# A change to a kernel

A Trainium2 kernel in raw Bass. Each change is traced through the code before it is run; then its result is given, and at the end why.

## The inputs

From the reference program:

~~~python
D_MODEL = 1024
BATCH = 1
SEQ = 512
DEPTH = 1
HEAD_DIM = 64
MIX_WIDTH = D_MODEL
ATTN_WIDTH = MIX_WIDTH // 2
FOURIER_WIDTH = MIX_WIDTH - ATTN_WIDTH
N_FOURIER_GROUPS = FOURIER_WIDTH // HEAD_DIM
N_Q_HEADS = ATTN_WIDTH // HEAD_DIM
Q_PER_KV = 4
N_KV_HEADS = N_Q_HEADS // Q_PER_KV
KV_WIDTH = N_KV_HEADS * HEAD_DIM
IN_PROJ_WIDTH = FOURIER_WIDTH + ATTN_WIDTH + 2 * KV_WIDTH
WINDOW = 128
BLOCK = 128
N_BUCKETS = 32
MAX_DISTANCE = 128
N_EXPERTS = 16
CAPACITY_FACTOR = 2
D_EXPERT = 1024
N_ADA = 6
EPS = 1e-6
DEPTH_2 = 2
BLOCK_Q = 128
NORM_EPS = 1e-6
MLA_HEADS = 8
MLA_Q_RANK = 256
MLA_KV_RANK = 128
MLA_NOPE = 64
MLA_ROPE = 32
MLA_V = 64
ROPE_BASE = 10000.0
DIFF_HEADS = 4
DIFF_QK = 64
DIFF_V = 2 * DIFF_QK
DIL_CONFIGS = ((128, 1), (512, 4), (2048, 16))
DIL_GROUPS = len(DIL_CONFIGS)
DIL_HEADS_PER_GROUP = 4
SB_HEADS = 4
D_FF = 2816
CONV_WIDTH = 3
EVEN_IN = sum(EVEN_SPLITS)
EVEN_OUT = MLA_HEADS * MLA_V + DIFF_HEADS * DIFF_V
SB_QKV = SB_HEADS * HEAD_DIM
def setup_inputs(seed=0):
    out = dict(first_inputs(seed))
    for name, value in second_inputs(seed + 1).items():
        if name != "x":
            out[name + "_2"] = value
    return out
def setup_inputs(seed=0):
    import zlib
    import numpy as np
    out = dict(_drawn_inputs(seed))
    spreads = {}
    factors = {'norm_mix_g': 8.0,
     'norm_ffn_g': 5.161,
     'b_fourier': 2.827,
     'q_norm_g': 8.0,
     'k_norm_g': 8.0,
     'sink': 8.0,
     'ev_cq_g_2': 6.716,
     'ev_ckv_g_2': 3.635,
     'ev_lam_k2_2': 34.176,
     'ffn_conv_b_2': 16.749,
     'ev_lam_q1_2': 8.0,
     'ev_lam_k1_2': 8.0,
     'ev_lam_q2_2': 5.296,
     'ev_subln_g_2': 8.0,
     'ev_post_g_2': 6.221,
     'od_pre_g_2': 5.303,
     'od_post_g_2': 6.708,
     'ffn_pre_g_2': 3.275,
     'ffn_post_g_2': 4.685}
    for name, (base, spread) in spreads.items():
        noise = np.random.default_rng([zlib.crc32(name.encode()), seed]).standard_normal(out[name].shape)
        drawn = base * np.exp(spread * noise) if base else spread * noise
        out[name] = __import__('jax').numpy.asarray(drawn.astype(out[name].dtype))
    for name, factor in factors.items():
        out[name] = (out[name] * factor).astype(out[name].dtype)
    return out
~~~

## The kernel

This version passes the check below. Parts that the changes do not touch are left out, as marked.

~~~python
import math
from contextlib import ExitStack
import numpy as np
import concourse.bass as bass
from concourse import mybir
F32 = mybir.dt.float32
ALU = mybir.AluOpType
ACT = mybir.ActivationFunctionType
AX_X = mybir.AxisListType.X
P = 128
S = 512
TT = S // P
D = 1024
DT = D // P
HD = 64
EPS = 1e-6
NEG = -1e30
N_HEADS, KV_HEADS = 8, 2
WIN = 128
N_BUCKETS, MAX_DIST = 32, 128
BIAS_W = 512
# ... lines 22 to 24 left out
DIFF_H, DIFF_V = 4, 128
# ... lines 26 to 28 left out
SB_H = 4
D_FF = 2816
FT = D_FF // P
RING = 8
# ... lines 33 to 53 left out
def shape_constants():
# ... lines 55 to 72 left out
    for g, (w, dil) in enumerate(DILS):
# ... lines 74 to 76 left out
    inv = (f(10000.0) ** (-np.arange(half, dtype=f) / f(half))).astype(f)
    ang = (np.arange(S, dtype=f)[:, None] * inv).astype(f)
# ... lines 79 to 85 left out
    norm = 1 / math.sqrt(S * HD)
    chan[:HD] = np.concatenate([np.cos(a), -np.sin(a)], axis=1) * norm
    table["chan_dft"] = chan.astype(f)
    r = np.arange(BIAS_W) - 255
    hb = N_BUCKETS // 2
# ... lines 91 to 95 left out
    bucket = np.where(r > 0, hb, 0) + np.where(n < me, n, large)
    hot = np.zeros((P, BIAS_W), f)
    hot[bucket, np.arange(BIAS_W)] = 1
    hot[N_BUCKETS] = np.where(n <= WIN, 0, NEG)
    table["bucket"] = hot + rc
# ... lines 101 to 104 left out
    const = np.concatenate(list(table.values()), axis=1)
    a = 2 * np.pi * (np.outer(np.arange(S), np.arange(S)) % S) / S
    dft = np.stack([np.cos(a), np.sin(a)]).astype(f)
    return const, at, dft
def build(nc, t, out, CONST_AT, stop=99):
    VEC = vec_columns()
    with ExitStack() as ctx:
# ... lines 112 to 114 left out
        def sem(name):
            if name not in sems:
                sems[name] = ctx.enter_context(nc.semaphore(name))
            return sems[name]
# ... lines 119 to 121 left out
        const = sb("const", [P, t["const"].shape[1]])
# ... lines 123 to 126 left out
        SQ = 3
        square = sb("square", [P, SQ, S])
        root = sb("root", [P, S])
        rstd = sb("rstd", [P, 2, S])
        normed = rstd
        WORK = 20000
        work = sb("work", [P, WORK])
        bank = [ctx.enter_context(nc.psum_tensor(f"bank{i}", [P, S], F32)) for i in range(8)]
        bias_dram = nc.dram_tensor("bias_rows", (N_HEADS, BIAS_W), F32, kind="Internal").ap()
# ... lines 136 to 141 stand in the diff
        def col(name, i=0):
            return vec[:, VEC[name] + i:VEC[name] + i + 1]
        class Area:
# ... lines 145 to 156 left out
        eps_col = small[:, 0:1]
# ... lines 158 to 169 left out
        x_tok = a.take(TT, D)
# ... lines 171 to 182 left out
        bias1 = a.take(N_HEADS, 3 * P)
        wf = a.take(8 * HD)
        relb = a.take(N_HEADS)
        bias_row = a.take(BIAS_W)
        s1 = a.take(3, 3 * P)
        pt1 = a.take(2, 3 * P)
        bias_up = a.take(N_HEADS, 3 * P)
# ... lines 190 to 257 left out
        def plan_cols(w, c0, n, used, count):
            kt = w.shape[0] // P
# ... lines 260 to 267 left out
        def loaded(eng, g):
            eng.wait_ge(slot_loaded[g % RING], loaded_at[g])
# ... lines 270 to 325 left out
        ev_out = [plan_cols(t["ev_w_out_2"][0], 256 * j, 256, sem("out2_done"), 2 * (j + 1)) for j in range(4)]
# ... lines 327 to 343 left out
        od_out = [plan_cols(t["od_w_out_2"][0], 512 * j, 512, sem("out3_done"), 4 * (j + 1)) for j in range(2)]
# ... lines 345 to 397 left out
        def attention_pe(pe, att, after_scores=None):
            name, units, _, s, pt, sbank, tbank, obank = att
# ... lines 400 to 432 left out
        def attention_act(act, att, before_unit=None):
            name, units, _, s, pt, sbank, tbank, obank = att
            n, u0 = len(units), FIRST_UNIT[name]
            for step in range(n + 2):
                if step < n:
# ... lines 438 to 441 left out
                    if name == "win":
                        h = units[u][4]
                        act.activation(st_sink[:, u % 2:u % 2 + 1], sink_b[:, h:h + 1], ACT.Exp,
                                       bias=st_neg[:, u % 2, 0:1])
                    for r, row in enumerate(units[u][0]):
                        a0, w = row[0][3], sum(x[4] for x in row)
                        e = act.activation(s[:, u % s.shape[1], a0:a0 + w], s[:, u % s.shape[1], a0:a0 + w], ACT.Exp,
                                           bias=st_neg[:, u % 2, r:r + 1], accum_out=st_den[:, u % 2, r:r + 1])
                    e.then_inc(sem("att_exp"), 1)
                if 0 <= step - 1 < n:
# ... lines 452 to 456 left out
                    for j in range(0, nb, 4):
                        w = P * min(4, nb - j)
                        c = act.activation(pt[u % 2][:, P * j:P * j + w], bank[tbank[u % len(tbank)][j // 4]][:, 0:w],
                                           ACT.Copy)
                    c.then_inc(sem("att_pt"), 1)
                if step - 2 >= 0:
                    u = step - 2
                    act.wait_ge(sem("att_pv"), u0 + u + 1)
                    vd = units[u][3]
                    act.activation(units[u][2], bank[obank[u % 2]][0:vd, 0:P], ACT.Copy).then_inc(sem("att_out"), 1)
        def attention_dve(dve, mark, att, before_unit=None):
            name, units, scale, s, pt, sbank, tbank, obank = att
# ... lines 469 to 472 left out
            for step in range(n + 1):
                u, v = step, step - 1
                if step < n:
# ... lines 476 to 481 left out
                    for row in units[u][0]:
                        for _, _, bias, a0, w in row:
                            o = dve.scalar_tensor_tensor(s[:, u % s.shape[1], a0:a0 + w], bank[sbank[u % len(sbank)][b]][:, 0:w],
                                                         scale, bias, ALU.mult, ALU.add)
# ... lines 486 to 488 left out
                    for r, row in enumerate(units[u][0]):
                        a0, w = row[0][3], sum(x[4] for x in row)
# ... lines 491 to 498 left out
                if step < n:
# ... lines 500 to 520 left out
        NORMS = [("mix", 8, 1, 8, 0), ("qk", 5, 5, 5, 0), ("ffn", 8, 1, 8, 0), ("evpre", 8, 1, 8, 0), ("c", 3, 2, 2, 0),
                 ("sub", 4, 4, 4, 0), ("evpost", 8, 1, 0, 8), ("fpre0", 8, 1, 8, 0), ("fpost0", 8, 1, 0, 8),
                 ("odpre", 8, 1, 8, 0), ("odpost", 8, 1, 0, 8), ("fpre1", 8, 1, 8, 0), ("fpost1", 8, 1, 0, 8)]
        BEFORE = {x[0]: tuple(sum(y[c] for y in NORMS[:i]) for c in range(1, 5)) for i, x in enumerate(NORMS)}
        WIDE = [x[0] for x in NORMS if x[0] not in ("qk", "c", "sub")]
        def scaled(name, n=1):
# ... lines 527 to 557 stand in the diff
            dve.reciprocal(rstd[:, n % 2, :], rstd[:, n % 2, :]).then_inc(sem("norm_inverse"), 1)
            dve.wait_ge(sem("norm_inverse"), n0 + n + 1)
            for o, x, g in scale_tiles:
                e = dve.scalar_tensor_tensor(o, x, g, rstd[:, n % 2, :], ALU.mult, ALU.mult)
            e.then_inc(sem("norm_scaled"), 1)
        def wide_square(act, name, k, x):
            s0 = BEFORE[name][0]
            if k >= SQ:
                act.wait_ge(sem("norm_summed"), s0 + k - SQ + 1)
            act.activation(square[:, k % SQ, :], x, ACT.Square).then_inc(sem("norm_squared"), 1)
        def wide_root(act, name):
            s0, n0, _, _ = BEFORE[name]
            act.wait_ge(sem("norm_summed"), s0 + DT)
            act.activation(root[:, :], bank[6][:, :], ACT.Sqrt, scale=1.0 / D, bias=eps_col)\
               .then_inc(sem("norm_root"), 1)
        def wide_sum(pe, name, k):
            s0 = BEFORE[name][0]
            pe.wait_ge(sem("norm_squared"), s0 + k + 1)
            pe.matmul(bank[6][:, :], ones, square[:, k % SQ, :], start=(k == 0), stop=(k == DT - 1))\
              .then_inc(sem("norm_summed"), 1)
        def wide_inverse(dve, name):
            n0 = BEFORE[name][1]
            dve.wait_ge(sem("norm_root"), n0 + 1)
            dve.reciprocal(root[:, :], root[:, :]).then_inc(sem("norm_inverse"), 1)
            dve.wait_ge(sem("norm_inverse"), n0 + 1)
# ... lines 583 to 587 left out
        def add_normed_dve(dve, name, src, gain):
            wide_inverse(dve, name)
            t0 = BEFORE[name][3]
# ... lines 591 to 600 left out
        def norm_x_act(act, name, ready):
            for k in range(DT):
                act.wait_ge(*ready(k))
# ... lines 604 to 608 left out
        def out_norm_act(act, step, name, o):
            for k in range(DT):
                copy_out(act, step, k, 4, o[:, k, :], P, S)
                act.wait_ge(sem(f"{step}_copied"), k + 1)
# ... lines 613 to 627 stand in the diff
                                   stop=(kt == len(st) - 1))
# ... lines 629 to 636 stand in the diff
            return (g, [v[:, k, c0:c0 + n] for k in range(kt)], [src[:, k, :] for k in range(kt)], n, S)
        def tokens(gv, src, i, c0, n):
            g, v = gv
            kt = v.shape[1]
            return (g, [src[:, k, P * i:P * i + P] for k in range(kt)], [v[:, k, c0:c0 + n] for k in range(kt)], P, n)
        def copy_out(eng, name, i, nb, o, m, w, scale=1.0):
            eng.wait_ge(sem(f"{name}_done"), i + 1)
            src = bank[i % nb][0:m, 0:w]
            eng.activation(o, src, ACT.Copy, scale=scale).then_inc(sem(f"{name}_copied"), 1)
        in1_tiles = ([tokens(in_u[j], hT, i, 0, 256) for j in range(2) for i in range(TT)]
                     + [(g, [v[:, k, r, :] for k in range(DT)], [hT[:, k, :] for k in range(DT)], P, S)
                        for g, v in in_q for r in range(2)]
                     + [features(in_kv, hT, 0)] + [tokens(in_kv, hT, i, P, P) for i in range(TT)])
        in1_out = ([(u_tok[:, i, 256 * j:256 * j + 256], P, 256) for j in range(2) for i in range(TT)]
                   + [(q1[:, i, :], P, S) for i in range(4)] + [(k1, P, S)] + [(v1[:, i, :], P, P) for i in range(TT)])
        evin_tiles = ([features(ev_cq, hT, 0), features(ev_cq, hT, P), features(ev_kv, hT, 0), features(ev_kv, hT, 64, 96)]
                      + [features(gv, hT, P * c) for gv in ev_dq + ev_dk for c in range(2)]
                      + [tokens(gv, hT, i, 0, 256) for gv in ev_dv for i in range(TT)])
        evin_out = ([(cq[:, 0, :], P, S), (cq[:, 1, :], P, S), (ckv, P, S), (kr[0:96], 96, S)]
                    + [(dq[:, h, :], P, S) for h in range(4)] + [(dk[:, h, :], P, S) for h in range(4)]
                    + [(dv[:, i, 256 * j:256 * j + 256], P, 256) for j in range(2) for i in range(TT)])
        odin_tiles = ([features(gv, hT, P * c) for gv in od_qk for c in range(2)]
                      + [tokens(gv, hT, i, 0, 256) for gv in od_v for i in range(TT)]
                      + [features(gv, hT, P * c) for gv in od_sqk for c in range(2)]
# ... lines 661 to 666 left out
        def sb_part(v, kt):
            return v[:, SB_COL[kt]:SB_COL[kt] + S - P * kt]
        block = ctx.enter_context(nc.Block())
        def sb_scores_pe(pe, h):
            if h:
                pe.wait_ge(sem("sb_keep"), h)
            for kt in range(TT):
                w = S - P * kt
                pe.matmul(bank[kt][:, 0:w], half(sk3, h)[:, h // 2, P * kt:P * kt + P],
                          half(sq3, h)[:, h // 2, P * kt:S], start=True, stop=True).then_inc(sem("sb_scores"), 1)
        def sb_after_pe(pe, h):
            pe.wait_ge(sem("sb_keep"), h + 1)
            for kt in reversed(range(TT)):
                if kt == 0 and h:
                    pe.wait_ge(sem("sb_out"), h)
                w = S - P * kt
                lk = sb_lk[h % 2]
                mm = pe.matmul(bank[4 + kt][:, 0:w], cst("later_keys"), sb_part(lk, kt), start=True, stop=(kt == TT - 1))
                for k2 in range(kt + 1, TT):
                    mm = pe.matmul(bank[4 + kt][:, P * (k2 - kt):w], ones, sb_part(lk, k2), start=False, stop=(k2 == TT - 1))
                mm.then_inc(sem("sb_after"), 1)
        def sb_values_pe(pe, h):
            pe.wait_ge(sem("sb_weights"), h + 1)
            for kt in range(TT):
                mm = pe.matmul(bank[4][0:HD, P * kt:S], sv3[:, kt, HD * h:HD * h + HD], sb_part(sb_a[h % 2], kt),
                               start=(kt == 0), stop=(kt == TT - 1))
            mm.then_inc(sem("sb_pv"), 1)
        def sb_log_act(act, h):
# ... lines 695 to 697 left out
            for kt in range(TT):
                act.wait_ge(sem("sb_scores"), TT * h + kt + 1)
                act.activation(sb_part(t, kt), bank[kt][:, 0:S - P * kt], ACT.Abs).then_inc(sem("sb_abs"), 1)
            act.wait_ge(sem("sb_abs"), TT * h + TT)
            act.activation(t, t, ACT.Exp, scale=-1.0).then_inc(sem("sb_small"), 1)
            act.wait_ge(sem("sb_small"), h + 1)
            act.activation(t, t, ACT.Ln, bias=1.0).then_inc(sem("sb_log"), 1)
# ... lines 705 to 707 left out
        def sb_out_act(act, h):
            act.wait_ge(sem("sb_pv"), h + 1)
            act.activation(half(ymix, h)[:, 2 + h // 2, :], bank[4][0:HD, :], ACT.Copy).then_inc(sem("sb_out"), 1)
        def sb_keep_dve(dve, link, h):
# ... lines 712 to 715 left out
            for kt in range(TT):
                o = dve.scalar_tensor_tensor(sb_part(lb, kt), bank[kt][:, 0:S - P * kt], 0.0, sb_part(t, kt), ALU.min, ALU.subtract)
            link(o)
            for kt in range(TT):
                o = dve.tensor_tensor(sb_part(lk, kt), sb_part(lb, kt), bank[kt][:, 0:S - P * kt], ALU.subtract)
            link(o)
            for kt in range(TT):
                d = sb_part(lk, kt)[:, 0:P]
                o = dve.tensor_tensor(d, d, cst("strict"), ALU.mult)
            o.then_inc(sem("sb_keep"), 1)
        def sb_sum_dve(dve, h):
            if h >= 2:
                dve.wait_ge(sem("sb_pv"), h - 1)
            for kt in reversed(range(TT)):
                dve.wait_ge(sem("sb_after"), TT * h + TT - kt)
                o = dve.tensor_tensor(sb_part(sb_a[h % 2], kt), bank[4 + kt][:, 0:S - P * kt], sb_part(sb_lb[h % 2], kt), ALU.add)
            o.then_inc(sem("sb_sum"), 1)
        def sb_weights_dve(dve, h):
            dve.wait_ge(sem("sb_exp"), h + 1)
            for kt in range(TT):
                d = sb_part(sb_a[h % 2], kt)[:, 0:P]
                o = dve.tensor_tensor(d, d, cst("strict"), ALU.mult)
# ... lines 738 to 745 stand in the diff
                    _, used, count = slabs[g - RING]
                    sp.wait_ge(used, count)
# ... lines 748 to 755 stand in the diff
                def moe_load(e, w, m):
                    slot = (MOE_0 + m) % RING
                    sp.dma_start(ring[:, slot, :].rearrange("p (k n) -> p k n", k=2), moe_source(e, w))\
                      .then_inc(slot_loaded[slot], 16)
                for m in range(RING):
                    _, used, count = slabs[MOE_0 - RING + m]
                    sp.wait_ge(used, count)
                    moe_load(0, m, m)
                with sp.Fori(0, PAIRS - 1) as i:
                    for s in range(2 * E_SLABS):
                        sp.wait_ge(sem("moe_used"), i * (2 * E_SLABS) + (s + 1))
                        moe_load(i * 2 + (RING + s) // E_SLABS, (RING + s) % E_SLABS, RING + s)
                for s in range(2 * E_SLABS - RING):
                    m = MOE_N - 2 * E_SLABS + RING + s
                    sp.wait_ge(sem("moe_used"), m - RING + 1)
                    moe_load(m // E_SLABS, m % E_SLABS, m)
            if stop >= 7:
                for g in range(MOE_0 + MOE_N, len(slabs)):
                    if stop < 8 and g > ev_out[-1][0]: break
                    if stop < 9 and g > ffn_w[0][1][-1][0]: break
                    if stop < 10 and g > od_out[-1][0]: break
                    load(g)
            for j in range(2):
                sp.wait_ge(sem("y_copied"), 4 * (j + 1))
                sp.dma_start(out[0][:, S * j:S * j + S].rearrange("(i p) d -> p i d", p=P), x_tok[:, :, S * j:S * j + S])\
                  .then_inc(sem("y_stored"), 16)
            sp.wait_ge(sem("y_stored"), 32)
        @block.gpsimd
        def _(pool):
# ... lines 785 to 788 left out
            pool.dma_start(sink_b, t["sink"].to_broadcast([P, N_HEADS])).then_inc(sem("gain_loaded"), 16)
            for i, name in enumerate(("ev_lam_q1_2", "ev_lam_k1_2", "ev_lam_q2_2", "ev_lam_k2_2")):
                pool.dma_start(lam_b[:, i, :], t[name].to_broadcast([P, HD])).then_inc(sem("lam_loaded"), 16)
            if stop >= 2:
# ... lines 793 to 795 left out
                pool.memset(chan_w, 0.0).then_inc(sem("chan_zero"), 1)
                pool.wait_ge(sem("chan_zero"), 1)
                pool.memset(relb[N_BUCKETS:N_BUCKETS + 1], 1.0).then_inc(sem("mask_row"), 1)
# ... lines 799 to 804 stand in the diff
            if stop >= 5:
                pool.wait_ge(sem("out1_done"), DT)
                pool.dma_start(w_rt, t["w_router"][0].rearrange("(k p) e -> p k e", p=P)).then_inc(sem("router_loaded"), 16)
        @block.tensor
        def _(pe):
            pe.wait_ge(sem("const_loaded"), 16)
            pe.wait_ge(sem("vec_loaded"), 16 * sum(len(g) for g in VEC_GROUPS))
            for g, group in enumerate(VEC_GROUPS):
                n = sum(x[1] for x in group)
# ... lines 814 to 816 left out
            pe.wait_ge(sem("x_loaded"), 16)
            for k in range(DT):
                if k >= 4:
                    pe.wait_ge(sem("x_copied"), k - 3)
                for i in range(TT):
                    mm = pe.transpose(bank[2 + k % 4][:, P * i:P * i + P], x_tok[:, i, P * k:P * k + P], ident)
# ... lines 823 to 826 left out
            def ada_slab(m):
                loaded(pe, ada_w[m][0])
# ... lines 829 to 836 left out
                    mm = pe.transpose(bank[ADA_BANK[c]][:, P * q:P * q + 97], mod_row[0:97, c, P * q:P * q + P],
                                      ident[0:97, 0:97])
                mm.then_inc(sem("ada_turned"), 1)
# ... lines 840 to 848 stand in the diff
                for c in range(2):
                    mm = pe.matmul(bank[4 + c][0:HD, :], cd[0:HD, HD * c:HD * c + HD], wf[0:HD, :], start=True, stop=True)
                mm.then_inc(sem("chan_done"), 1)
                for c in range(2):
                    g, v = dft_w[c]
                    loaded(pe, g)
# ... lines 855 to 863 left out
                pe.wait_ge(sem("dft_copied"), 2 * TT)
                for f in range(TT):
                    for c in range(2):
# ... lines 867 to 885 stand in the diff
                ada_turn(1)
                project_pe(pe, "out1", [0, 1, 2, 3],
                           [features(gv, ymix, P * c) for gv in out1_w for c in range(2)])
# ... lines 889 to 915 left out
            if stop >= 6:
# ... lines 917 to 922 left out
                with pe.Fori(0, PAIRS) as i:
# ... lines 924 to 962 left out
                            pe.wait_ge(sem("scattered"), i * DT + (k - 1))
                        pe.matmul(bank[(7, 2)[k % 2]][:, :], y_e[:, P * k:P * k + P], g_T, start=True, stop=True)\
                          .then_inc(sem("scatter_done"), 1)
# ... lines 966 to 973 stand in the diff
                pe.wait_ge(*scaled("c", 2))
                for h in range(MLA_H):
                    if h >= 2:
# ... lines 977 to 981 left out
                    pe.matmul(bank[2 + h % 2][0:96, :], cst("rope_swap")[0:96, 0:96], q_mla[0:96, h, :], start=True, stop=True)\
                      .then_inc(sem("mlaq_done"), 1)
                pe.matmul(bank[4][0:96, :], cst("rope_swap")[0:96, 0:96], kr[0:96, :], start=True, stop=True)\
                  .then_inc(sem("kr_swapped"), 1)
                g, v = ev_ukv
                loaded(pe, g)
                pe.wait_ge(sem("mlaq_roped"), MLA_H)
                vv = v[:, 0, :].rearrange("p (h c) -> p h c", h=MLA_H)
                project_pe(pe, "mlak", [0, 1, 2, 3],
                           [(g, [vv[:, h, 0:NOPE]], [ckv], NOPE, S) for h in range(MLA_H)]
                           + [(g, [ckv[:, P * i:P * i + P]], [vv[:, :, NOPE:NOPE + VD]], P, S) for i in range(TT)])
                pe.wait_ge(sem("mlak_copied"), MLA_H + TT)
                pe.wait_ge(sem("krope_ready"), 1)
                attention_pe(pe, MLA_A)
# ... lines 996 to 1005 stand in the diff
                for j, (g, v) in enumerate(up):
                    loaded(pe, g)
                    for b in range(2):
                        if j >= 3:
                            pe.wait_ge(sem(f"up{i}_conv"), 2 * (j - 3) + b + 1)
                        for k in range(DT):
                            if j == 0 and b == 0:
                                pe.wait_ge(*scaled(f"fpre{i}", k + 1))
# ... lines 1014 to 1016 left out
                for j, (g, v) in enumerate(down):
                    loaded(pe, g)
# ... lines 1019 to 1027 left out
                ffn_pe(0)
            if stop >= 9:
                norm_x_pe(pe, "odpre")
                project_pe(pe, "odin", [0, 1, 2, 3], odin_tiles, ready=lambda k: scaled("odpre", k + 1))
# ... lines 1032 to 1037 stand in the diff
                    if step == -1:
                        sb_scores_pe(pe, 0)
# ... lines 1040 to 1051 stand in the diff
                pe.wait_ge(*added("fpost1", k + 1))
                if k >= 4:
                    pe.wait_ge(sem("y_copied"), k - 3)
# ... lines 1055 to 1058 left out
        def _(act):
            flat = {n: t[n] for n in VEC}
            for g, group in enumerate(VEC_GROUPS):
# ... lines 1062 to 1068 left out
            for g, group in enumerate(VEC_GROUPS):
                n = sum(x[1] for x in group)
                act.wait_ge(sem("vec_turned"), g + 1)
                act.activation(vec[:, P * g:P * g + n], bank[g % 2][:, 0:n], ACT.Copy).then_inc(sem("vec_copied"), 1)
            act.wait_ge(sem("vec_copied"), len(VEC_GROUPS))
            act.activation(silu_c, vec[:, VEC["c"]:VEC["c"] + DT], ACT.Silu).then_inc(sem("silu_c"), 1)
            for k in range(DT):
                act.wait_ge(sem("x_turned"), k + 1)
                act.activation(xT[:, k, :], bank[2 + k % 4][:, :], ACT.Copy).then_inc(sem("x_copied"), 1)
# ... lines 1078 to 1081 left out
            def ada_rows(c):
                act.wait_ge(sem("rest_zero" if c else "rows_zero"), 1)
                act.wait_ge(sem("ada_used"), DT * (c + 1))
                for j in range(TT):
                    r = act.activation(mod_row[32 * j:32 * j + 1, c, :], bank[ADA_BANK[c]][32 * j:32 * j + 1, :], ACT.Copy)
                r.then_inc(sem("ada_row"), 1)
            ada_rows(0)
            for k in range(DT):
                act.wait_ge(*scaled("mix", k + 1))
                act.activation(hT[:, k, :], hT[:, k, :], ACT.Identity, bias=mod[:, k:k + 1]).then_inc(sem("h1_ready"), 1)
# ... lines 1092 to 1100 stand in the diff
                    w = bank[4 + c][0:HD, :].rearrange("p (f b d) -> p f b d", b=2, d=HD)
                    for b in range(2):
                        act.activation(chan_w[HD * b:HD * b + HD, c, :, HD * b:HD * b + HD], w[:, :, b, :], ACT.Copy)\
                           .then_inc(sem("chan_copied"), 1)
                for i in range(2 * TT):
                    act.wait_ge(sem("dft_done"), i + 1)
                    act.activation(seq_dft[:, i // TT, i % TT, :], bank[i % 4][:, :], ACT.Copy).then_inc(sem("dft_copied"), 1)
                for f in range(TT):
                    act.wait_ge(sem("four_done"), f + 1)
# ... lines 1110 to 1126 stand in the diff
                norm_x_act(act, "ffn", lambda k: (sem("out1_copied"), k + 1))
                for k in range(DT):
                    act.wait_ge(*scaled("ffn", k + 1))
                    act.activation(hT[:, k, :], hT[:, k, :], ACT.Identity, bias=mod[:, 24 + k:25 + k]).then_inc(sem("h2_ready"), 1)
                for n in range(2 * TT):
                    act.wait_ge(sem("htok_turned"), n + 1)
                    act.activation(h_tok[:, n // 2, S * (n % 2):S * (n % 2) + S], bank[n % 4][:, :], ACT.Copy)\
# ... lines 1134 to 1137 left out
                act.activation(aff_T[0:N_EXP, :], bank[5][0:N_EXP, :], ACT.Copy).then_inc(sem("affT_copied"), 1)
            if stop >= 6:
                with act.Fori(0, PAIRS) as i:
                    act.wait_ge(sem("gathered"), i + 1)
                    act.activation(x_in[:, 0:4, :].rearrange("p a b -> p (a b)"), bank[0][:, :], ACT.Copy)
                    act.activation(x_in[:, 4:8, :].rearrange("p a b -> p (a b)"), bank[1][:, :], ACT.Copy)\
                       .then_inc(sem("xin_copied"), 1)
                    act.wait_ge(sem("hotg_turned"), i + 1)
                    act.activation(g_T, bank[2][:, :], ACT.Copy).then_inc(sem("gT_copied"), 1)
                    for e in range(2):
# ... lines 1148 to 1150 left out
                        act.activation(act_T.rearrange("p a b -> p (a b)"), bank[5][:, :], ACT.Copy)\
                           .then_inc(sem("actT_copied"), 1)
                        act.wait_ge(sem("moe_used"), i * (2 * E_SLABS) + (E_SLABS * (e + 1)))
                        for c in range(2):
                            act.activation(y_e[HD * e:HD * e + HD, S * c:S * c + S], bank[6][HD * c:HD * c + HD, :], ACT.Copy)\
                               .then_inc(sem("y_copied_e"), 1)
                    act.wait_ge(sem("scatter_done"), i * DT + DT)
            if stop >= 7:
# ... lines 1159 to 1166 stand in the diff
                for h in range(MLA_H):
                    act.wait_ge(sem("mlak_done"), h + 1)
                    act.activation(k_mla[0:NOPE, h, :], bank[h % 4][0:NOPE, :], ACT.Copy).then_inc(sem("mlak_copied"), 1)
                for i in range(TT):
                    act.wait_ge(sem("mlak_done"), MLA_H + i + 1)
                    act.activation(v_mla[:, i, :], bank[(MLA_H + i) % 4][:, :], ACT.Copy).then_inc(sem("mlak_copied"), 1)
# ... lines 1173 to 1179 stand in the diff
                cb, cw = VEC["ffn_conv_b_2"] + 44 * i, VEC["ffn_conv_w_2"] + 132 * i
                for j in range(FT):
                    for b in range(2):
# ... lines 1183 to 1187 left out
                        act.activation(conv[:, j % 2, b, :], bank[2 * (j % 3) + b][:, :], ACT.Identity,
                                       scale=vec[:, cw + 88 + f:cw + 89 + f], bias=vec[:, cb + f:cb + f + 1])\
# ... lines 1190 to 1193 left out
                for n, m in enumerate(DOWN_ORDER):
# ... lines 1195 to 1198 left out
            if stop >= 9:
                norm_x_act(act, "odpre", lambda k: added("fpost0", k + 1))
                sq_at = len(odin_out) - TT - 4
                for i, (o, m, w) in enumerate(odin_out):
# ... lines 1203 to 1208 left out
                for h in range(SB_H):
                    sb_exp_act(act, h)
                    if h + 2 < SB_H:
                        sb_log_act(act, h + 2)
                    sb_out_act(act, h)
                out_norm_act(act, "out3", "odpost", out_odd)
            if stop >= 10:
                ffn_act(1)
            for k in range(DT):
                act.wait_ge(sem("y_turned"), k + 1)
                act.activation(x_tok[:, :, P * k:P * k + P], bank[k % 4][:, :].rearrange("p (i d) -> p i d", i=TT), ACT.Copy)\
                   .then_inc(sem("y_copied"), 1)
        @block.vector
        def _(dve):
# ... lines 1223 to 1229 left out
            dve.memset(eps_col, EPS).then_inc(sem("eps_set"), 1)
# ... lines 1231 to 1245 left out
            def ada_gain(o, scale, g):
                link(dve.scalar_tensor_tensor(o[:, :], mod[:, scale:scale + DT], 1.0, vec[:, VEC[g]:VEC[g] + DT], ALU.add, ALU.mult))
# ... lines 1248 to 1254 left out
            if stop >= 3:
                dve.wait_ge(sem("bias_copied"), N_HEADS)
# ... lines 1257 to 1340 left out
            def ffn_dve(i):
# ... lines 1342 to 1357 left out
                for n, m in enumerate(DOWN_ORDER):
                    dve.wait_ge(sem("norm_squared"), BEFORE[f"fpost{i}"][0] + n + 1)
# ... lines 1360 to 1362 left out
            if stop >= 8:
                dve.wait_ge(*added("evpost"))
# ... lines 1365 to 1385 left out
            if stop >= 10:
                dve.wait_ge(*added("odpost"))
# ... lines 1388 to 1393 left out
def kernel(**inputs):
# ... lines 1395 to 1397 left out
    const, const_at, dft = shape_constants()
# ... lines 1399 to 1406 left out
~~~

## The check

Each version is built for the chip and then run in the instruction-level simulator with its race detector on. The run must end, and the outputs must be finite and agree with the reference within bounds. A version can fail by a data race, a semaphore race, a deadlock, NaN or inf, wrong values, a read of memory that it has not written, or a refusal by the build. The simulator fills memory that was never written with NaN and refuses most reads of bytes that still belong to an earlier tile.

## Change 1, to the kernel above

~~~diff
--- before.py
+++ after.py
@@ -136,6 +136,7 @@
         def cst(name):
             a, w = CONST_AT[name]
             return const[:, a:a + w]
+        FIRST = CONST_AT["head_ones"][0] + P
         ident, ones, head_ones = cst("ident"), cst("ones"), cst("head_ones")
         rel, causal = cst("rel"), cst("causal")
         ymix = hT
@@ -527,31 +528,27 @@
             return sem("norm_scaled"), BEFORE[name][2] + n
         def added(name, k=DT):
             return sem("x_added"), BEFORE[name][3] + k
-        def rms_act(act, name, norms):
+        def rms_square(act, name, norms, n, j):
+            i = sum(len(x[0]) for x in norms[:n]) + j
+            if i >= SQ:
+                act.wait_ge(sem("norm_summed"), BEFORE[name][0] + i - SQ + 1)
+            act.activation(square[:, i % SQ, :], norms[n][0][j], ACT.Square).then_inc(sem("norm_squared"), 1)
+        def rms_root(act, name, norms, n):
+            act.wait_ge(sem("norm_summed"), BEFORE[name][0] + sum(len(x[0]) for x in norms[:n + 1]))
+            if n >= 2:
+                act.wait_ge(*scaled(name, n - 1))
+            act.activation(rstd[:, n % 2, :], bank[6 + n % 2][:, :], ACT.Sqrt, scale=norms[n][2], bias=eps_col)\
+               .then_inc(sem("norm_root"), 1)
+        def rms_sum(pe, name, norms, n):
             s0, n0, _, _ = BEFORE[name]
-            i = 0
-            for n, (srcs, _, inv) in enumerate(norms):
-                for x in srcs:
-                    if i >= SQ:
-                        act.wait_ge(sem("norm_summed"), s0 + i - SQ + 1)
-                    act.activation(square[:, i % SQ, :], x, ACT.Square).then_inc(sem("norm_squared"), 1)
-                    i += 1
-                act.wait_ge(sem("norm_summed"), s0 + i)
-                if n >= 2:
-                    act.wait_ge(*scaled(name, n - 1))
-                act.activation(rstd[:, n % 2, :], bank[6 + n % 2][:, :], ACT.Sqrt, scale=inv, bias=eps_col)\
-                   .then_inc(sem("norm_root"), 1)
-        def rms_pe(pe, name, norms):
-            s0, n0, _, _ = BEFORE[name]
-            i = 0
-            for n, (srcs, m, _) in enumerate(norms):
-                if n >= 2:
-                    pe.wait_ge(sem("norm_root"), n0 + n - 1)
-                for j in range(len(srcs)):
-                    pe.wait_ge(sem("norm_squared"), s0 + i + 1)
-                    pe.matmul(bank[6 + n % 2][:, :], m, square[:, i % SQ, :], start=(j == 0), stop=(j == len(srcs) - 1))\
-                      .then_inc(sem("norm_summed"), 1)
-                    i += 1
+            srcs, m, _ = norms[n]
+            i = sum(len(x[0]) for x in norms[:n])
+            if n >= 2:
+                pe.wait_ge(sem("norm_root"), n0 + n - 1)
+            for j in range(len(srcs)):
+                pe.wait_ge(sem("norm_squared"), s0 + i + j + 1)
+                pe.matmul(bank[6 + n % 2][:, :], m, square[:, (i + j) % SQ, :], start=(j == 0), stop=(j == len(srcs) - 1))\
+                  .then_inc(sem("norm_summed"), 1)
         def rms_dve(dve, name, n, scale_tiles):
             n0 = BEFORE[name][1]
             dve.wait_ge(sem("norm_root"), n0 + n + 1)
@@ -613,15 +610,16 @@
                 wide_square(act, name, k, o[:, k, :])
             wide_root(act, name)
         q1_tiles = [q1[:, i, :] for i in range(4)]
+        QK_AT = 2 * TT
         NORM_QK = [([x], head_ones, 1.0 / HD) for x in q1_tiles + [k1]]
         NORM_C = [([cq[:, 0, :], cq[:, 1, :]], ones, 1.0 / 256), ([ckv], ones, 1.0 / 128)]
         NORM_SUB = [([ymix[:, 4 + h, :]], ones, 1.0 / DIFF_V) for h in range(DIFF_H)]
-        def project_pe(pe, name, banks, tiles, ready=None, norm=None):
+        def project_pe(pe, name, banks, tiles, ready=None, norm=None, after=None, started=0):
             for i, (g, st, mv, m, w) in enumerate(tiles):
                 loaded(pe, g)
                 if i >= len(banks):
                     pe.wait_ge(sem(f"{name}_copied"), i - len(banks) + 1)
-                for kt in range(len(st)):
+                for kt in range(started if i < len(banks) else 0, len(st)):
                     if ready and i == 0:
                         pe.wait_ge(*ready(kt))
                     mm = pe.matmul(bank[banks[i % len(banks)]][0:m, 0:w], st[kt], mv[kt], start=(kt == 0),
@@ -629,8 +627,18 @@
                 mm.then_inc(sem(f"{name}_done"), 1)
                 if norm and i >= 1:
                     wide_sum(pe, norm, i - 1)
+                if after:
+                    after(i)
             if norm:
                 wide_sum(pe, norm, len(tiles) - 1)
+        def start_pe(pe, banks, tiles, kts, after=None):
+            for i, b in enumerate(banks):
+                g, st, mv, m, w = tiles[i]
+                loaded(pe, g)
+                for kt in range(kts):
+                    pe.matmul(bank[b][0:m, 0:w], st[kt], mv[kt], start=(kt == 0), stop=False)
+                if after:
+                    after(i)
         def features(gv, src, c0, n=P):
             g, v = gv
             kt = v.shape[1]
@@ -738,8 +746,7 @@
             o.then_inc(sem("sb_weights"), 1)
         @block.sync
         def _(sp):
-            sp.dma_start(x_tok, t["x"][0].rearrange("(i p) d -> p i d", p=P)).then_inc(sem("x_loaded"), 16)
-            sp.dma_start(const[:, :], t["const"]).then_inc(sem("const_loaded"), 16)
+            sp.dma_start(const[:, 0:FIRST], t["const"][:, 0:FIRST]).then_inc(sem("const_loaded"), 16)
             def load(g):
                 pieces, _, _ = slabs[g]
                 if g >= RING:
@@ -748,8 +755,10 @@
                 for o, i in pieces:
                     sp.dma_start(o, i).then_inc(slot_loaded[g % RING], 16)
             sp.wait_ge(sem("vec_loaded"), 16 * sum(len(g) for g in VEC_GROUPS))
+            sp.dma_start(x_tok, t["x"][0].rearrange("(i p) d -> p i d", p=P)).then_inc(sem("x_loaded"), 16)
             for g in range(RING):
                 load(g)
+            sp.dma_start(const[:, FIRST:], t["const"][:, FIRST:]).then_inc(sem("tables_loaded"), 16)
             for g in range(RING, MOE_0):
                 load(g)
             if stop >= 6:
@@ -799,6 +808,10 @@
                 pool.dma_start(wf[0:HD].rearrange("c (g d) -> c g d", g=8), t["w_fourier"][0].rearrange("g c d -> c g d"))\
                     .then_inc(sem("wf_loaded"), 16)
                 pool.dma_start(relb[0:N_BUCKETS], t["rel_bias"]).then_inc(sem("relb_loaded"), 16)
+                pool.wait_ge(sem("bias_stored"), 16)
+                for h in range(N_HEADS):
+                    pool.dma_start(bias_up[:, h, :], bass.AP(bias_dram.tensor, h * BIAS_W, [[1, P], [1, 3 * P]]))\
+                        .then_inc(sem("bias_loaded"), 16)
                 pool.wait_ge(sem("four_done"), TT)
                 pool.wait_ge(sem("mask_row"), 1)
                 pool.memset(mod_row[:, 1:ADA_C, :], 0.0).then_inc(sem("rest_zero"), 1)
@@ -840,9 +853,24 @@
             for m in range(DT):
                 ada_slab(m)
             ada_turn(0)
-            project_pe(pe, "in1", [0, 1, 2, 3], in1_tiles, ready=lambda k: (sem("h1_ready"), k + 1))
+            def in1_after(i):
+                if i == 0:
+                    pe.wait_ge(sem("tables_loaded"), 16)
+                    pe.wait_ge(sem("relb_loaded"), 16)
+                    pe.wait_ge(sem("mask_row"), 1)
+                    pe.matmul(bank[5][0:N_HEADS, :], relb[0:N_BUCKETS + 1, :], cst("bucket")[0:N_BUCKETS + 1, :], start=True,
+                              stop=True).then_inc(sem("bias_sum"), 1)
+                if QK_AT < i <= QK_AT + len(NORM_QK):
+                    rms_sum(pe, "qk", NORM_QK, i - QK_AT - 1)
+            project_pe(pe, "in1", [0, 1, 2, 3], in1_tiles, ready=lambda k: (sem("h1_ready"), k + 1), after=in1_after)
             if stop >= 2:
-                rms_pe(pe, "qk", NORM_QK)
+                pe.wait_ge(sem("bias_loaded"), 16 * N_HEADS)
+                for h in range(N_HEADS):
+                    if h >= 2:
+                        pe.wait_ge(sem("bias_copied"), h - 1)
+                    pe.matmul(bank[4 + h % 2][:, 0:3 * P], cst("flip"), bias_up[:, h, :], start=True, stop=True)\
+                      .then_inc(sem("bias_flipped"), 1)
+                pe.wait_ge(sem("bias_copied"), N_HEADS)
                 pe.wait_ge(sem("wf_loaded"), 16)
                 pe.wait_ge(sem("in1_copied"), len(in1_tiles))
                 cd = cst("chan_dft")
@@ -867,19 +895,8 @@
                         mm = pe.matmul(bank[f][:, :], chan_w[:, c, f, :], seq_dft[:, c, f, :], start=(c == 0), stop=(c == 1))
                     mm.then_inc(sem("four_done"), 1)
             if stop >= 3:
-                pe.wait_ge(sem("relb_loaded"), 16)
-                pe.wait_ge(sem("mask_row"), 1)
-                pe.matmul(bank[6][0:N_HEADS, :], relb[0:N_BUCKETS + 1, :], cst("bucket")[0:N_BUCKETS + 1, :], start=True,
-                          stop=True).then_inc(sem("bias_sum"), 1)
                 pe.wait_ge(sem("four_copied"), TT)
                 pe.wait_ge(*scaled("qk", 5))
-                pe.wait_ge(sem("bias_loaded"), 16 * N_HEADS)
-                for h in range(N_HEADS):
-                    if h >= 2:
-                        pe.wait_ge(sem("bias_copied"), h - 1)
-                    pe.matmul(bank[6 + h % 2][:, 0:3 * P], cst("flip"), bias_up[:, h, :], start=True, stop=True)\
-                      .then_inc(sem("bias_flipped"), 1)
-                pe.wait_ge(sem("bias_copied"), N_HEADS)
                 attention_pe(pe, WIN_A, lambda u: ada_slab(DT + u // 2) if u % 2 else None)
             if stop >= 4:
                 pe.wait_ge(*att_end("win", "out"))
@@ -966,8 +983,8 @@
                     pe.wait_ge(sem("scattered"), i * DT + DT)
             if stop >= 7:
                 norm_x_pe(pe, "evpre")
-                project_pe(pe, "evin", [0, 1, 2, 3], evin_tiles, ready=lambda k: scaled("evpre", k + 1))
-                rms_pe(pe, "c", NORM_C)
+                project_pe(pe, "evin", [0, 1, 2, 3], evin_tiles, ready=lambda k: scaled("evpre", k + 1),
+                           after=lambda i: rms_sum(pe, "c", NORM_C, i - 2) if i in (2, 3) else None)
                 pe.wait_ge(sem("evin_copied"), len(evin_tiles))
                 g, v = ev_uq
                 loaded(pe, g)
@@ -996,10 +1013,10 @@
                 pe.wait_ge(*att_end("mla", "out"))
                 attention_pe(pe, DIFF_A)
                 pe.wait_ge(*att_end("diff", "out"))
-                rms_pe(pe, "sub", NORM_SUB)
-                pe.wait_ge(*scaled("sub", DIFF_H))
-                project_pe(pe, "out2", [0, 1, 2, 3], [features(gv, ymix, P * c) for gv in ev_out for c in range(2)],
-                           norm="evpost")
+                out2_tiles = [features(gv, ymix, P * c) for gv in ev_out for c in range(2)]
+                start_pe(pe, [0, 1, 2, 3], out2_tiles, 4, lambda i: rms_sum(pe, "sub", NORM_SUB, i))
+                project_pe(pe, "out2", [0, 1, 2, 3], out2_tiles, started=4, norm="evpost",
+                           ready=lambda k: scaled("sub", k - 3))
             def ffn_pe(i):
                 norm_x_pe(pe, f"fpre{i}")
                 up, down = ffn_w[i]
@@ -1032,6 +1049,7 @@
                 pe.wait_ge(sem("odin_copied"), len(odin_tiles))
                 attention_pe(pe, DIL_A)
                 pe.wait_ge(*att_end("dil", "out"))
+                out3_tiles = [features(gv, ymix, P * c) for gv in od_out for c in range(4)]
                 for step in range(-1, SB_H):
                     if step >= 0:
                         sb_after_pe(pe, step)
@@ -1040,12 +1058,12 @@
                         sb_scores_pe(pe, 1)
                     elif step + 2 < SB_H:
                         sb_scores_pe(pe, step + 2)
+                    if step == SB_H - 1:
+                        start_pe(pe, [0, 1, 2, 3], out3_tiles, 2)
                     if step >= 0:
                         sb_values_pe(pe, step)
                 pe.wait_ge(sem("sb_out"), SB_H)
-                project_pe(pe, "out3", [0, 1, 2, 3],
-                           [features(gv, ymix, P * c) for gv in od_out for c in range(4)],
-                           norm="odpost")
+                project_pe(pe, "out3", [0, 1, 2, 3], out3_tiles, started=2, norm="odpost")
             if stop >= 10:
                 ffn_pe(1)
             for k in range(DT):
@@ -1092,9 +1110,20 @@
             act.wait_ge(sem("lam_used"), 1)
             for i, (o, m, w) in enumerate(in1_out):
                 copy_out(act, "in1", i, 4, o, m, w)
+                if i == 0:
+                    act.wait_ge(sem("bias_sum"), 1)
+                    act.activation(bias_row[0:N_HEADS, :], bank[5][0:N_HEADS, :], ACT.Copy).then_inc(sem("bias_row"), 1)
+                    act.wait_ge(sem("bias_row"), 1)
+                    act.dma_start(bias_dram, bias_row[0:N_HEADS]).then_inc(sem("bias_stored"), 16)
+                if QK_AT <= i < QK_AT + len(NORM_QK):
+                    act.wait_ge(sem("in1_copied"), i + 1)
+                    rms_square(act, "qk", NORM_QK, i - QK_AT, 0)
+                if QK_AT + 2 <= i < QK_AT + 2 + len(NORM_QK):
+                    rms_root(act, "qk", NORM_QK, i - QK_AT - 2)
             if stop >= 2:
-                act.wait_ge(sem("in1_copied"), len(in1_out))
-                rms_act(act, "qk", NORM_QK)
+                for h in range(N_HEADS):
+                    act.wait_ge(sem("bias_flipped"), h + 1)
+                    act.activation(bias1[:, h, :], bank[4 + h % 2][:, 0:3 * P], ACT.Copy).then_inc(sem("bias_copied"), 1)
                 act.wait_ge(sem("chan_zero"), 1)
                 act.wait_ge(sem("chan_done"), 1)
                 for c in range(2):
@@ -1110,17 +1139,6 @@
                     act.activation(ymix[:, f, :], bank[f][:, :], ACT.Identity, bias=col("b_fourier", f))\
                        .then_inc(sem("four_copied"), 1)
             if stop >= 3:
-                act.wait_ge(sem("bias_sum"), 1)
-                act.activation(bias_row[0:N_HEADS, :], bank[6][0:N_HEADS, :], ACT.Copy).then_inc(sem("bias_row"), 1)
-                act.wait_ge(sem("bias_row"), 1)
-                act.dma_start(bias_dram, bias_row[0:N_HEADS]).then_inc(sem("bias_stored"), 16)
-                act.wait_ge(sem("bias_stored"), 16)
-                for h in range(N_HEADS):
-                    act.dma_start(bias_up[:, h, :], bass.AP(bias_dram.tensor, h * BIAS_W, [[1, P], [1, 3 * P]]))\
-                      .then_inc(sem("bias_loaded"), 16)
-                for h in range(N_HEADS):
-                    act.wait_ge(sem("bias_flipped"), h + 1)
-                    act.activation(bias1[:, h, :], bank[6 + h % 2][:, 0:3 * P], ACT.Copy).then_inc(sem("bias_copied"), 1)
                 attention_act(act, WIN_A, lambda u: ada_rows(1) if u == 2 * DT + 4 else None)
                 ada_rows(2)
             if stop >= 5:
@@ -1159,8 +1177,11 @@
                 norm_x_act(act, "evpre", lambda k: (sem("scattered"), (PAIRS - 1) * DT + k + 1))
                 for i, (o, m, w) in enumerate(evin_out):
                     copy_out(act, "evin", i, 4, o, m, w)
-                act.wait_ge(sem("evin_copied"), len(evin_out))
-                rms_act(act, "c", NORM_C)
+                    if i < 3:
+                        act.wait_ge(sem("evin_copied"), i + 1)
+                        rms_square(act, "c", NORM_C, i // 2, i % 2)
+                    if i in (4, 5):
+                        rms_root(act, "c", NORM_C, i - 4)
                 for h in range(MLA_H):
                     act.wait_ge(sem("mlaq_done"), 2 * h + 1)
                     act.activation(q_mla[0:96, h, :], bank[h % 2][0:96, :], ACT.Copy).then_inc(sem("mlaq_copied"), 1)
@@ -1173,7 +1194,9 @@
                 attention_act(act, MLA_A)
                 attention_act(act, DIFF_A)
                 act.wait_ge(*att_end("diff", "out"))
-                rms_act(act, "sub", NORM_SUB)
+                for h in range(DIFF_H):
+                    rms_square(act, "sub", NORM_SUB, h, 0)
+                    rms_root(act, "sub", NORM_SUB, h)
                 out_norm_act(act, "out2", "evpost", out_even)
             def ffn_act(i):
                 norm_x_act(act, f"fpre{i}", lambda k: added(("evpost", "odpost")[i], k + 1))
~~~

### Trace

1. The diff in order.
   - `FIRST` is the column after `head_ones`.
   - `rms_act` and `rms_pe` split into `rms_square`, `rms_root` and `rms_sum`: square slots 0-2, banks 6/7, `norm_*` semaphores.
   - `project_pe` gains `after` and `started`. `start_pe` opens banks 0-3 early.
   - SP splits the const load (`const_loaded`, `tables_loaded`) and issues x after `vec_loaded`.
   - Pool takes over the eight `bias_up` loads.
   - PE puts the bias sum in bank 5 after in1 tile 0, qk sums inside in1, and flips on banks 4/5 before `chan_dft`.
   - evin carries the "c" sums, out2 starts with 4 k-tiles, out3 with 2.
   - ACT mirrors these.

2. Const split. Before `tables_loaded`, PE reads `ident` (transposes), `ones` (mix `wide_sum`) and in1 operands. Are `ident` and `ones` inside `0:FIRST`? The table order is in omitted lines, though the unpacking order `ident, ones, head_ones` agrees with it. Later readers (`bucket`, `flip`, `chan_dft`, `rope_swap`) follow PE's wait in `in1_after(0)`. The printed DVE readers, such as `strict`, sit behind PE results. Any early DVE reader is unseen.

3. Can `tables_loaded` be starved? SP issues it after `load(0..7)`, none of which waits on a used slab, and before `load(8)`. The in1 slabs follow the eight ada slabs, so the DMA is already issued by the time tile 0 runs. `x_loaded` now follows the `vec_loaded` wait; PE needs vec first anyway.

4. Bias chain. PE after tile 0 waits tables, `relb_loaded` and `mask_row`; Pool issues both of the latter before its new `bias_stored` wait. ACT copies tile 0 (`in1_done` 1), waits `bias_sum`, copies bank 5, waits `bias_row`, and stores with 16. Pool waits 16 and then issues eight loads, 128 in total, and PE waits `16 * N_HEADS`. Only the full total is waited on, so completion order among the loads is irrelevant. The last DRAM element for a row is 127 + 383 = 510 < 512. Pool's next wait is `four_done`, which needs no later Pool work. No cycle.

5. Is bank 5 free at tile 0? Bank `2 + k % 4` covers 5 for x turns; the mix squares and hence `h1_ready` 8 follow those copies. If `ADA_BANK[0]` is 5, the mod values it produced feed the gain and bias behind `h1_ready`. Flips: h=0 uses bank 4, h=1 uses bank 5, whose ACT read precedes the store and so `bias_loaded`. From h=2, `bias_copied >= h-1` frees the bank. `bias_copied` 8 is awaited before the chan matmuls on 4/5.

6. Memory for the moved bias buffers. `bias_up` and `bias1` are now written before the DFT work. Do they alias u_tok, chan_w or seq_dft? Sizes: u 2048, q 2048, k 512, v 512, chan_w 1024, seq_dft 4096 make 10240. bias1 3072, wf 512, relb 8, bias_row 512, s1 1152, pt1 768 and bias_up 3072 make 9096. The sum is 19336, inside WORK 20000 without x_tok. wf and relb, from the same run of `take` calls, are already live early. The offsets are omitted, but disjoint placement fits, with x_tok overlaid since it is dead after turning.

7. The qk pipeline. `QK_AT` = 8; in1 has 8 + 4 + 1 + 4 = 17 tiles, so q sits at 8..11 and k at 12.
   - ACT i=8: copy, wait `in1_copied` 9, square 0. i=9: square 1. i=10: square 2, root 0 (summed 1). i=11: square 3 (summed 1), root 1 (summed 2). i=12: square 4 (summed 2), root 2 (summed 3, scaled 1). i=13: root 3. i=14: root 4 (summed 5, scaled 3).
   - PE i=9: sum 0 needs squared 1, from ACT i=8. i=11: sum 2 needs squared 3 and root 1, both from ACT i=10. i=12: sum 3 needs root 2 from ACT i=11. i=13: sum 4 needs squared 5 and root 3, both from ACT i=12, which needs `in1_done` 13.
   - `mm.then_inc` is issued before `after(i)`, so each ACT trip is fed and nothing circular forms between the two.

8. DVE must deliver scaled 1 while in1 is unfinished. Would it wait for all 17 copies first? Printed `rms_dve` opens with `norm_root >= n0+n+1` only; its call site is omitted. The old `n >= 2` wait also required DVE to interleave. In-place q scaling follows its square through summed and root.

9. Removed waits: `in1_copied` 17 before squares is replaced per tile by `in1_copied, i+1`. ACT's own `bias_stored` wait moved to Pool, the new issuer. PE still waits `scaled("qk", 5)` before attention reuses banks.

10. Norm "c". ACT i=0,1,2 give squares (0,0), (0,1), (1,0), matching `i // 2, i % 2`. PE sum 0 after tile 2 needs squared 2; sum 1 after tile 3 needs squared 3. Roots at i=4 and 5 need summed 2 and 3. Bank 6 was read by the evpre root, which scaled evpre closes; bank 7's last scatter is closed by `scattered`.

11. Norm "sub" with out2. PE fills bank 0 with kt 0..3, then sum 0; bank 1, sum 1; bank 2, sum 2 after root 1; bank 3, sum 3 after root 2. ACT alternates square h and root h; square 3 needs summed 1, root 2 needs scaled 1. Consistent. Open groups: the Trainium skill's PSUM page says a start clears bits for its own bank and quadrants only; the sums are in 6/7, so banks 0-3 keep their bits. `project_pe` resumes at kt=4 with `start` false, and `ready(4)` = scaled 1 up to `ready(7)` = scaled 4. Tiles 4..7 start at 0. Tiles 0..3 touch ev_out slabs 0 and 1, released only by out2_done 2 and 4, so the data stays put.

12. evpost then uses bank 6 and square 0. Root 3 of sub waited for all sums, and scaled 4 covers root reads.

13. out3. At step 3, `sb_after_pe(3)` waits `sb_keep` 4, so DVE is done with scores of head 3 in banks 0-3 and ACT's Abs reads came before it. No later scores exist since step + 2 = 5. `start_pe` reads ymix 0 and 1, complete by `att_end("dil","out")`; heads write ymix 2 and 3. Its four tiles all use od_out slab 0. `sb_values_pe` writes bank 4, a different bank. After `sb_out` 4 the groups resume at kt=2 of 4 and stop at 3. Would the slab load be stuck? Its ring predecessor lies among odin slabs, long used.

14. Values: every accumulation has the same terms in the same order; operands stay fp32 with unchanged partition starts. New DMA issuers touch only DRAM and SBUF.

15. No fault appears on the printed lines. The riskiest new access is the early writing of `bias_up` and `bias1` while u_tok and the DFT buffers live, closed by the 19336-of-20000 fit of successive `a.take` calls. Next is the qk interleave, closed by root 2 landing at ACT i=12 ahead of PE's wait at i=13. Forecast: the version passes, the residue being hidden offsets and hidden DVE order.

Verdict before the run: it passes the check (chance of passing: 80 in 100).

### Result

The version passed the check.

## Why change 1 passed

A near version failed with a semaphore race:

~~~text
SemaphoreRace: SP (I-63) increments semaphore 123:const_loaded from 16 to 32 and is not ordered after PE (I-613)'s wait for it >= 16, which can be met by SP (I-52) (incremented it to 16) and also by this update: on hardware the wait may pass after either.
~~~

From that version to this one:

~~~diff
--- before.py
+++ after.py
@@ -759,5 +759,5 @@
             for g in range(RING):
                 load(g)
-            sp.dma_start(const[:, FIRST:], t["const"][:, FIRST:]).then_inc(sem("const_loaded"), 16)
+            sp.dma_start(const[:, FIRST:], t["const"][:, FIRST:]).then_inc(sem("tables_loaded"), 16)
             for g in range(RING, MOE_0):
                 load(g)
@@ -856,5 +856,5 @@
             def in1_after(i):
                 if i == 0:
-                    pe.wait_ge(sem("const_loaded"), 32)
+                    pe.wait_ge(sem("tables_loaded"), 16)
                     pe.wait_ge(sem("relb_loaded"), 16)
                     pe.wait_ge(sem("mask_row"), 1)
~~~

The easiest break is the split const load. Two SP DMAs now fill `const`, and PE starts on the first with `pe.wait_ge(sem("const_loaded"), 16)` at the head of its block. The passing version counts the second on `tables_loaded`, and PE waits on that only in `in1_after(0)`, before it reads `cst("bucket")`.

The near version put both DMAs on `const_loaded`. SP issues the second without waiting for PE's first wait or for the first DMA's completion, so the message reports the step from 16 to 32 as able to meet PE (I-613)'s wait for 16, besides SP (I-52). The later wait for 32 does not repair the earlier one.

The deciding rule is in the message: an update that can also meet a wait must be ordered after it, or after the increments that the wait counts. The DMA page gives the chip's reason: a DMA's increments arrive as engines finish, so two in flight on one semaphore can fill a count of 16 before the first has landed. PE could then read unfinished `ident` or `ones`; a chip run of either version was not run.

The qk interleave also closes: PE's sum at i=13 needs `norm_root` 3, which ACT issues at i=12 after `in1_done` 13, incremented before PE's wait.

The trace in hindsight. The forecast was right. Steps 4, 7, 10, 11 and 13 did most of the work. The counts of steps 4 and 6 recompute: 128 for `bias_loaded` and last DRAM index 510 in step 4, 19336 words in step 6. Step 3 asked whether `tables_loaded` could be starved but never why the second DMA needs its own semaphore, which is the danger the near run shows. Step 2 rested on the unseen table order, step 3 on the slab order, step 6 on unseen offsets and step 8 on the unseen DVE call site. The pass settles these doubts for the simulator only.

To carry over. When one DMA is split into two and a consumer starts after the first part, check that no increment of the second can meet the first part's wait: a separate semaphore, or an issue ordered after that wait or after the first DMA's completion.
